# A change to a kernel

A Trainium2 kernel in Tile. Each change is traced through the code before it is run; then its result is given, and at the end why.

## The inputs

From the reference program:

~~~python
D_MODEL = 1024
BATCH = 1
SEQ = 256
DEPTH = 1
ROPE_THETA = 10000.0
NORM_EPS = 1e-6
GN_EPS = 1e-5
RET_HEADS = 4
RET_DK = 64
RET_DV = 128
RET_CHUNK = 128
NSA_HEADS = 8
NSA_KV_HEADS = 2
NSA_DK = 64
NSA_GROUP = NSA_HEADS // NSA_KV_HEADS
CMP_BLOCK = 32
CMP_STRIDE = 16
CMP_HID = 256
SLC_BLOCK = 64
SLC_TOPK = 16
SLC_LOCAL = 2
WINDOW = 512
NSA_QBLOCK = 128
SEL_BIG = 1e9
NEG = -1e30
D_RET = RET_HEADS * RET_DV
D_NSA = NSA_HEADS * NSA_DK
D_MIX = D_RET + D_NSA
RET_QK = RET_HEADS * RET_DK
NSA_KV = NSA_KV_HEADS * NSA_DK
NSA_GATES = 3 * NSA_HEADS
SPLITS = [RET_QK, RET_QK, D_RET, D_RET, D_NSA] + [NSA_KV] * 6 + [NSA_GATES]
IN_COLS = sum(SPLITS)
D_FF = 2816
CONV_WIDTH = 3
HGRN_HEADS = 8
HGRN_DK = 128
HGRN_DV = D_MODEL // HGRN_HEADS
HGRN_KEY_WIDTH = HGRN_HEADS * HGRN_DK
HGRN_WIDTH = HGRN_HEADS * HGRN_DV
HGRN_CHUNK = 64
HYENA_WIDTH = D_MODEL
HYENA_SHORT = 3
HYENA_BANDS = 16
HYENA_EMB = 1 + 2 * HYENA_BANDS
HYENA_FILTER_HIDDEN = 64
PEER_HEADS = 8
def setup_inputs(seed=0):
    out = dict(first_inputs(seed))
    for name, value in second_inputs(seed + 1).items():
        if name != "x":
            out[name + "_2"] = value
    return out
def setup_inputs(seed=0):
    import zlib
    import numpy as np
    out = dict(_drawn_inputs(seed))
    spreads = {}
    factors = {'ret_gn_w': 3.49,
     'cmp_k_pos': 46.385,
     'cmp_v_pos': 5.25,
     'norm_mix_post': 3.033,
     'norm_ffn_pre': 3.095,
     'norm_ffn_post': 4.147,
     'norm_mix_g_2': 7.52,
     'hgrn_lb_logits_2': 8.0,
     'hgrn_norm_g_2': 41.799,
     'hyena_conv_b_2': 31.188,
     'filt_w1_2': 3.268,
     'filt_b1_2': 8.0,
     'filt_freq1_2': 8.0,
     'filt_w2_2': 3.158,
     'filt_b2_2': 8.0,
     'filt_freq2_2': 8.0,
     'filt_w3_2': 2.987,
     'filt_decay_2': 8.0,
     'norm_ffn_g_2': 50.008,
     'norm_final_g_2': 22.667}
    for name, (base, spread) in spreads.items():
        noise = np.random.default_rng([zlib.crc32(name.encode()), seed]).standard_normal(out[name].shape)
        drawn = base * np.exp(spread * noise) if base else spread * noise
        out[name] = __import__('jax').numpy.asarray(drawn.astype(out[name].dtype))
    for name, factor in factors.items():
        out[name] = (out[name] * factor).astype(out[name].dtype)
    return out
~~~

## The kernel

This version passes the check below. Parts that the changes do not touch are left out, as marked.

~~~python
import math
from contextlib import ExitStack
import numpy as np
import concourse.bass as bass
import concourse.tile as tile
from concourse import mybir
from concourse._compat import with_exitstack
import concourse._compat as _compat
def _warn_once_fixed(msg, *args, **kwargs):
    kwargs.pop("level", None)
    pass
_compat.warn_once_per_call_stack = _warn_once_fixed
_compat.log.warn_once_per_call_stack = _warn_once_fixed
try:
    import concourse.bass as _b
    _b.log.warn_once_per_call_stack = _warn_once_fixed
except Exception:
    pass
F32 = mybir.dt.float32
F32R = mybir.dt.float32r
BF = mybir.dt.bfloat16
I32 = mybir.dt.int32
U32 = mybir.dt.uint32
AF = mybir.ActivationFunctionType
OP = mybir.AluOpType
AX = mybir.AxisListType
PS = bass.MemoryType.PSUM
T = 256
D = 1024
NEG = -1e30
# ... lines 31 to 40 left out
    def rope(pos):
        ang = (pos.astype(f)[None, :] * inv[(p % 32)][:, None]).astype(f)
        return np.cos(ang).astype(f), (np.sin(ang) * sign[:, None]).astype(f)
# ... lines 44 to 105 left out
    def pack_a(w, cols):
        wc = w[:, np.concatenate(cols)].reshape(8, 128, len(cols), 128)
        return np.ascontiguousarray(wc.transpose(2, 1, 0, 3)).reshape(len(cols), 128, 1024)
    def pack_b(w):
        k, n = w.shape
        wc = w.reshape(k // 256, 2, 128, n // 512, 512)
        return np.ascontiguousarray(wc.transpose(3, 0, 2, 1, 4)).reshape(n // 512, k // 256, 128, 1024)
# ... lines 113 to 172 left out
def tile_block(ctx: ExitStack, tc: tile.TileContext, a, out):
    nc = tc.nc
    E = ctx.enter_context
    cons = E(tc.tile_pool(name="cons", bufs=1))
    wp = E(tc.tile_pool(name="wp", bufs=1))
    hpool = E(tc.tile_pool(name="hT", bufs=1))
    xst = ExitStack()
    act = xst.enter_context(tc.tile_pool(name="act", bufs=1))
    psum = E(tc.tile_pool(name="psum", bufs=1, space=PS))
    NRAW, NHI = 4, 3
    def pmm(shape, dt=F32):
        return psum.tile(shape, dt, name="mm", bufs=4)
    def pax(shape, dt=F32):
        return psum.tile(shape, dt, name="ax", bufs=4)
    ident = cons.tile([128, 128], F32, name="ident")
    mhalf = cons.tile([128, 8], F32, name="mhalf")
    nc.vector.memset(mhalf, -0.5)
    def f32(ap):
        return ap.bitcast(F32)
    sides = []
    def pump(n):
        while n > 0 and sides:
            try:
                next(sides[0])
                n -= 1
            except StopIteration:
                sides.pop(0)
    def beside(gen):
        sides.append(gen)
        return gen
    def finish(gen):
        while gen in sides:
            pump(1)
    def flush():
        pump(1 << 30)
    def zipped(*gens):
        gens = list(gens)
        while gens:
            for g in list(gens):
                try:
                    yield next(g)
                except StopIteration:
                    gens.remove(g)
    cnt = [0]
    def chunk(src, n=1024, pool_lo=0.0, gate=None):
        r = wp.tile([128, n], F32, name="wraw", bufs=NRAW)
        nc.sync.dma_start(r, src)
        hi = wp.tile([128, n], F32R, name="whi", bufs=NHI)
        if gate is not None:
            nc.vector.tensor_copy(hi[:, 0:1], gate[0][:, 0:1])
        nc.scalar.activation(hi, r, AF.Copy)
        lo = wp.tile([128, n], F32R, name="wlo", bufs=3)
        if gate is not None:
            nc.vector.tensor_copy(lo[:, 0:1], gate[1][:, 0:1])
        cnt[0] += 1
        eng = nc.gpsimd if (cnt[0] * pool_lo) % 1.0 + pool_lo >= 1.0 else nc.vector
        eng.tensor_tensor(lo, r, f32(hi), OP.subtract)
        return hi, lo
    def split(hi, lo, src):
        nc.scalar.activation(hi, src, AF.Copy)
        nc.vector.tensor_tensor(lo, src, f32(hi), OP.subtract)
    def lin_a(ps, w, xs, pool=None):
        (wh, wl), (xh, xl) = w, xs
        for k in range(8):
            s = slice(k * 128, k * 128 + 128)
            nc.tensor.matmul(ps, wh[:, s], xh[:, k, :], start=(k == 0), stop=False)
            nc.tensor.matmul(ps, wh[:, s], xl[:, k, :], start=False, stop=False)
        for k in range(8):
            s = slice(k * 128, k * 128 + 128)
            nc.tensor.matmul(ps, wl[:, s], xh[:, k, :], start=False, stop=(k == 7))
    def lin_b(ps2, w, xs, k0, nk, first, last, n=512, tiles=(0, 1)):
        (wh, wl), (xh, xl) = w, xs
        for i in tiles:
            ti = slice(i * 128, i * 128 + 128)
            for q, (wt, xt) in enumerate(((wh, xh), (wh, xl), (wl, xh))):
                for k in range(nk):
                    nc.tensor.matmul(ps2[i], xt[:, k0 + k, ti], wt[:, k * n:(k + 1) * n],
                                     start=(first and q == 0 and k == 0),
                                     stop=(last and q == 2 and k == nk - 1))
    def bcast_row(name):
        src = a[name]
        t = act.tile([128, D], F32, name="nw", bufs=2)
        nc.sync.dma_start(t, bass.AP(tensor=src.tensor, offset=src.offset, ap=[[0, 128], [1, D]]))
        return t
    def rstd_of(ss, n, scale, eps):
        nc.vector.tensor_scalar(ss, ss, scale, eps, op0=OP.mult, op1=OP.add)
        r = cons.tile([128, n], F32, name="rstd", bufs=4)
        nc.gpsimd.tensor_tensor(r, ss, mhalf[:, :n], OP.pow)
        return r
    junk = act.tile([128, D], BF, name="junk")
    def rstd_sum(ss):
        nc.vector.tensor_tensor(ss[:, 0:1], ss[:, 0:1], ss[:, 1:2], OP.add)
        return rstd_of(ss[:, 0:1], 1, 1.0 / D, 1e-6)
    def square_sum(ss, h, src):
        nc.scalar.activation(junk[:, :512], src, AF.Square, accum_out=ss[:, h:h + 1])
    def half(h):
        return slice(h * 512, h * 512 + 512)
    class Norm:
        def __init__(self, x, nw):
            self.x, self.nw = x, nw
            self.hi = hpool.tile([128, 8, T], F32R, name="hThi", bufs=1)
            self.lo = hpool.tile([128, 8, T], F32R, name="hTlo", bufs=1)
            self.ss, self.xw, self.dg = {}, {}, {}
        def square(self, i, h):
            if i not in self.ss:
                self.ss[i] = cons.tile([128, 2], F32, name="ss", bufs=4)
            square_sum(self.ss[i], h, self.x[:, i, half(h)])
        def weigh(self, i):
            self.xw[i] = act.tile([128, D], F32, name="xn", bufs=2)
            for h in range(2):
                nc.vector.tensor_tensor(self.xw[i][:, half(h)], self.x[:, i, half(h)], self.nw[:, half(h)], OP.mult)
        def ready(self, i):
            r = rstd_sum(self.ss[i])
            self.dg[i] = act.tile([128, 128], F32, name="diag", bufs=2)
            nc.vector.tensor_scalar(self.dg[i], ident, r, None, op0=OP.mult)
        def turn(self, i):
            ti = slice(i * 128, i * 128 + 128)
            for h in range(2):
                p = pax([128, 4, 128])
                for k in range(4):
                    kk = h * 4 + k
                    nc.tensor.matmul(p[:, k, :], self.xw[i][:, kk * 128:kk * 128 + 128], self.dg[i],
                                     start=True, stop=True)
                split(self.hi[:, h * 4:h * 4 + 4, ti], self.lo[:, h * 4:h * 4 + 4, ti], p)
    class Post:
        def __init__(self, x, nw, norm):
            self.x, self.nw, self.norm = x, nw, norm
            self.ss, self.y = {}, {}
        def piece(self, i, h, ps):
            if i not in self.ss:
                self.ss[i] = cons.tile([128, 2], F32, name="ssp", bufs=2)
                self.y[i] = act.tile([128, D], F32, name="xn", bufs=2)
            square_sum(self.ss[i], h, ps)
            nc.vector.tensor_tensor(self.y[i][:, half(h)], ps, self.nw[:, half(h)], OP.mult)
        def finish(self, i):
            r = rstd_sum(self.ss[i])
            for h in range(2):
                xh = self.x[:, i, half(h)]
                nc.vector.scalar_tensor_tensor(xh, self.y[i][:, half(h)], r, xh, op0=OP.mult, op1=OP.add)
                self.norm.square(i, h)
            self.norm.weigh(i)
            self.norm.ready(i)
    drm = E(tc.tile_pool(name="dram", bufs=1, space=bass.MemoryType.DRAM))
    kfd = drm.tile([8, 128, 512], F32, name="kfd")
    abs_, dftws = [], []
    def filters(fp):
        dftw = fp.tile([128, 2, 2, 128], F32, name="dftw")
        nc.sync.dma_start(dftw, a["dft"][:, 0:512].rearrange("p (c i f) -> p c i f", c=2, i=2))
        dftws.append(dftw)
        tcol = fp.tile([128, 4], F32, name="ftcol")
        nc.sync.dma_start(tcol, a["tcol"])
        fvec = fp.tile([64, 4], F32, name="fvec")
        nc.sync.dma_start(fvec, a["fvec"])
        fw1 = fp.tile([33, 64], F32, name="fw1")
        nc.sync.dma_start(fw1, a["fw1"])
        fw2 = fp.tile([64, 64], F32, name="fw2")
        nc.sync.dma_start(fw2, a["fw2"])
        zT = fp.tile([33, T], F32, name="zT")
        nc.sync.dma_start(zT, a["zT"])
        hid = zT
        for l, wt in enumerate((fw1, fw2)):
            p = pax([128, T])
            nc.tensor.matmul(p[:64], wt, hid, start=True, stop=True)
            y = fp.tile([64, T], F32, name="siny")
            nc.vector.tensor_scalar(y, p[:64], fvec[:, 2 * l:2 * l + 1], fvec[:, 2 * l + 1:2 * l + 2],
                                    op0=OP.add, op1=OP.mult)
            n = fp.tile([64, T], F32, name="sinn", bufs=1)
# ... lines 340 to 347 left out
            hid = fp.tile([64, T], F32, name=f"fhid{l}")
# ... lines 349 to 351 left out
        for j in range(8):
            w3 = fp.tile([64, 2, 128], F32, name="fw3", bufs=2)
            nc.sync.dma_start(w3, a["fw3"][j].rearrange("p (d c) -> p d c", d=2))
            dec = fp.tile([128, 2, 128], F32, name="fdec", bufs=2)
# ... lines 356 to 360 left out
            win = fp.tile([128, 2, 2, 128], F32, name="fwin", bufs=1)
            for i in range(2):
                nc.tensor.matmul(pf[:, i], fhid[:, i * 128:i * 128 + 128], w3, start=True, stop=True)
                nc.scalar.activation(win[:, i], dec, AF.Exp, scale=tcol[:, i:i + 1])
            w4, p4 = (t.rearrange("p i d c -> p (i d) c") for t in (win, pf))
            nc.vector.tensor_tensor(w4[:, 1:4], p4[:, 1:4], w4[:, 1:4], OP.mult)
            nc.vector.scalar_tensor_tensor(w4[:, 0], p4[:, 0], tcol[:, 2:3], w4[:, 0], op0=OP.mult, op1=OP.mult)
            ab = fp.tile([128, 2, 2, 128], F32, name="fab", bufs=4)
            nc.gpsimd.tensor_tensor(ab[:, 0], win[:, :, 1], win[:, :, 0], OP.add)
            nc.gpsimd.tensor_tensor(ab[:, 1], win[:, :, 1], win[:, :, 0], OP.subtract)
            abs_.append(ab)
            yield
    def spectra(fp):
        for j in range(8):
# ... lines 375 to 379 left out
            od = fp.tile([128, 2, 2, 128], F32, name="fod", bufs=2)
            nc.scalar.activation(od, pk, AF.Copy)
            kf = fp.tile([128, 2, 2, 128], F32, name="fkf", bufs=1)
            nc.gpsimd.tensor_tensor(kf[:, 0], od[:, 0], od[:, 1], OP.add)
            nc.gpsimd.tensor_tensor(kf[:, 1], od[:, 0], od[:, 1], OP.subtract)
            nc.sync.dma_start(kfd[j], kf.rearrange("p a b c -> p (a b c)"))
            yield
    warm = act.tile([128, 512], BF, name="nw", bufs=2)
    nc.gpsimd.memset(warm, 0.0)
    wps = pax([128, 512])
    for _ in range(16):
        nc.tensor.matmul(wps, warm[:, :128], warm, start=True, stop=True)
    x = act.tile([128, 2, D], F32, name="x", bufs=1)
# ... lines 393 to 410 left out
    fpool = fst.enter_context(tc.tile_pool(name="filt", bufs=1))
    filt, specs = filters(fpool), spectra(fpool)
    def way_out(src, nk, xT, post, ahead, aside):
        for hf in range(2):
            pp = [pmm([128, 512]) for _ in range(2)]
            n = nk - hf * NHI
            for c in range(n):
                w = ahead.pop(0) if ahead else chunk(src[hf, c])
                lin_b(pp, w, xT, c * 2, 2, c == 0, c == nk - 1)
                aside(hf, c)
            if hf == 0:
                for i in range(2):
                    post.piece(i, 0, pp[i])
        flush()
        ws = [(c, chunk(src[1, c])) for c in range(n, nk)]
        for i in range(2):
# ... lines 427 to 430 left out
    def turned(nrm):
        next(specs)
        nrm.turn(0)
        for _ in range(3):
            next(specs)
        nrm.turn(1)
        return nrm.hi, nrm.lo
    b1 = ExitStack()
    pool = b1.enter_context(tc.tile_pool(name="b1", bufs=1))
    rope = pool.tile([128, 672], F32, name="rope")
    perm, cosT, sinT = rope[:, 0:128], rope[:, 128:384], rope[:, 384:640]
    ccos, csin = rope[:, 640:656], rope[:, 656:672]
    decay = pool.tile([128, 4, T], F32, name="decay")
    nsac = pool.tile([128, 232], F32, name="nsac")
# ... lines 445 to 447 left out
    cmask = pool.tile([128, 128], BF, name="cmask")
    identb = pool.tile([128, 128], BF, name="identb")
    gnw = pool.tile([128, 4], F32, name="gnw")
    qk = pool.tile([128, 10, T], F32, name="qk")
    silT = pool.tile([128, 4, T], F32, name="silT")
    vb = pool.tile([128, 2, 768], F32, name="vb")
    gate = pool.tile([128, 2, 24], F32, name="gate")
    mixT = (pool.tile([128, 8, T], F32R, name="mixhi"), pool.tile([128, 8, T], F32R, name="mixlo"))
    kc = pool.tile([128, 2, 128], F32, name="kc")
    nc.gpsimd.memset(kc, 0.0)
    vch = pool.tile([128, 8, 64], F32, name="vch")
    flat = {}
    for s in "kv":
        pos = pool.tile([128, 2, 16], F32, name=f"pos{s}")
        fl = pool.tile([128, 16, 2, 16], F32, name=f"flat{s}")
        nc.gpsimd.memset(fl, 0.0)
        flat[s] = (fl, pos)
    def tables():
        nc.sync.dma_start(rope, a["rope"])
        yield
        nc.sync.dma_start(decay, a["decay"].rearrange("p (h t) -> p h t", h=4))
        nc.sync.dma_start(nsac, a["nsa"])
        nc.sync.dma_start(gnw, a["gnw"])
        for s in "kv":
            nc.sync.dma_start(flat[s][1], a[f"c{s}pos"].rearrange("p (b j) -> p b j", b=2))
        nc.vector.tensor_copy(identb, ident)
        nc.vector.tensor_copy(cmask, nsac[:, 0:128])
        yield
    def rope_to(dst, src_ps, n, cos, sin, scale=1.0):
        q = pool.tile([128, T], F32, name="qraw", bufs=2)
        nc.scalar.activation(q[:, :n], src_ps, AF.Copy, scale=scale)
        late.append((rope_rest, (dst, q, n, cos, sin)))
    def catch_up():
        while late:
            f, args = late.pop(0)
            f(*args)
    late = []
    def rope_rest(dst, q, n, cos, sin):
        p2 = pax([128, T])
        nc.tensor.matmul(p2[:, :n], perm, q[:, :n], start=True, stop=True)
        t1 = pool.tile([128, T], F32, name="rt1", bufs=2)
        nc.gpsimd.tensor_tensor(t1[:, :n], q[:, :n], cos, OP.mult)
        t2 = pool.tile([128, T], F32, name="rt2", bufs=2)
        nc.vector.tensor_tensor(t2[:, :n], p2[:, :n], sin, OP.mult)
        nc.vector.tensor_tensor(dst, t1[:, :n], t2[:, :n], OP.add)
    def proj_v():
        pv = [[pmm([128, 512]) for _ in range(2)] for _ in range(2)]
        for k in range(8):
            wh, wl = pre[k] if k < 2 else chunk(a["wb1"][k], 792)
            for i in range(2):
                ti = slice(i * 128, i * 128 + 128)
# ... lines 499 to 502 left out
            if k > 2:
                pump(1)
        for i in range(2):
            nc.scalar.activation(gate[:, i, :], pv[i][1][:, 256:280], AF.Sigmoid)
            nc.vector.tensor_copy(vb[:, i, 0:512], pv[i][0])
            nc.vector.tensor_copy(vb[:, i, 512:768], pv[i][1][:, 0:256])
    def proj(j, bank=pmm):
        w = chunk(a["wa1"][j])
        ps = bank([128, T])
        lin_a(ps, w, hT)
        catch_up()
        if j < 10:
            rope_to(qk[:, j, :], ps, T, cosT, sinT, 0.125 if 4 <= j < 8 else 1.0)
        elif j < 12:
            fl, pos = flat["kv"[j - 10]]
            v = ps.rearrange("p (n a b) -> p a n b", a=8, b=2)
            for g in range(2):
                gs_ = slice(g * 64, g * 64 + 64)
                for par in range(2):
                    for half in range(2):
                        hs = slice(half * 8, half * 8 + 8)
                        nc.vector.tensor_tensor(
                            fl[par * 64:par * 64 + 64, hs, g, 0:15], v[gs_, :, half:half + 15, par],
                            pos[gs_, par, hs].unsqueeze(2).to_broadcast([64, 8, 15]), OP.add)
        else:
            h = j - 12
            nc.scalar.activation(decay[:, h, :], ps, AF.Copy)
            nc.vector.tensor_scalar(silT[:, h, :], ps, gnw[:, h:h + 1], None, op0=OP.mult)
    def compress():
        hidT, w2 = {}, {}
        for s in "kv":
            fl, pos = flat[s]
            ph = pax([128, 256])
            for c in range(4):
                w1 = wp.tile([128, 4, 256], F32, name="wraw", bufs=NRAW)
                nc.sync.dma_start(w1, a[f"c{s}w1"][c].rearrange("p (j n) -> p j n", j=4))
                for jj in range(4):
                    nc.tensor.matmul(ph[jj * 32:jj * 32 + 32], fl[:, c * 4 + jj].rearrange("p g n -> p (g n)"),
                                     w1[:, jj, :], start=(c == 0), stop=(c == 3))
                yield
            part = pool.tile([128, 256], F32, name="hidp")
            nc.scalar.activation(part, ph, AF.Copy)
            yield
            pt = pax([128, 2, 32])
            for c in range(2):
                nc.tensor.matmul(pt[:, c, :], part[:, c * 128:c * 128 + 128], stack, start=True, stop=True)
            hidT[s] = pool.tile([128, 2, 2, 16], F32, name=f"hidT{s}")
            nc.scalar.activation(hidT[s].rearrange("p c g n -> p c (g n)"), pt, AF.Gelu_apprx_tanh)
            w2[s] = pool.tile([128, 2, 64], F32, name=f"w2{s}")
# ... lines 552 to 558 left out
        ct = pool.tile([128, 2, 16], F32, name="ct")
        st = pool.tile([128, 2, 16], F32, name="st")
        nc.gpsimd.tensor_copy(ct, ccos.unsqueeze(1).to_broadcast([128, 2, 16]))
        nc.gpsimd.tensor_copy(st, csin.unsqueeze(1).to_broadcast([128, 2, 16]))
        fl2 = lambda t: t.rearrange("p g n -> p (g n)")
        rope_to(kc[:, :, 0:16], pk.rearrange("p (g n) -> p g n", g=2), 32, ct, st)
# ... lines 565 to 567 left out
        hv4 = pool.tile([128, 2, 2, 4, 16], F32, name="hv4")
# ... lines 569 to 576 left out
    ROWS = (slice(0, 64), slice(64, 128))
    def retain():
        s0 = pool.tile([128, 4, T], F32, name="rs0")
        s1 = pool.tile([128, 4, 128], F32, name="t2k", bufs=2)
        for dst, t0, n in ((s0, 0, T), (s1, 128, 128)):
# ... lines 582 to 586 left out
            for hh in range(2):
                nc.vector.tensor_tensor(dst[:, hh::2, :], p[hh], decay[:, hh::2, 0:n], OP.mult)
            yield
        for i in range(2):
# ... lines 591 to 597 left out
            mu = pool.tile([128, 4], F32, name="mu", bufs=2)
            nc.vector.tensor_reduce(mu, po, AX.X, OP.add)
            nc.vector.tensor_scalar(mu, mu, 1.0 / 128, None, op0=OP.mult)
            cen = pool.tile([128, 4, 128], F32, name="cen", bufs=2)
            nc.vector.tensor_tensor(cen, po, mu.unsqueeze(2).to_broadcast([128, 4, 128]), OP.subtract)
            sq = pool.tile([128, 4, 128], F32, name="t2k", bufs=2)
            nc.scalar.activation(sq, cen, AF.Square)
            va = pool.tile([128, 4], F32, name="va", bufs=2)
# ... lines 606 to 610 left out
    def retain_out():
        for _ in range(4):
            yield
        for i in range(2):
            pt = pax([128, 4, 128])
            for h in range(4):
                nc.tensor.transpose(pt[:, h, :], ret[i][:, h, :], ident)
            ti = slice(i * 128, i * 128 + 128)
            y = pool.tile([128, 4, 128], F32, name="t2k", bufs=2)
            nc.vector.tensor_tensor(y, pt, silT[:, :, ti], OP.mult)
            split(mixT[0][:, 0:4, ti], mixT[1][:, 0:4, ti], y)
            yield
    ecs, pcTs, pOs, sms, PTs = {}, {}, {}, {}, {}
    def attend_cmp(i, bank=pax):
        ti = slice(i * 128, i * 128 + 128)
        ec = pool.tile([128, 8, 16], F32, name="ec", bufs=2)
        pc = [bank([128, 4, 128]) for _ in range(2)]
        for b in range(4):
            for g, q in enumerate(ROWS):
                nc.tensor.matmul(pc[g][:, b, :], qk[q, 4 + b, ti], kc[q, g, :], start=True, stop=True)
        for g in range(2):
            nc.vector.tensor_tensor(ec[:, g * 4:g * 4 + 4], pc[g][:, :, 0:16],
                                    nvalid[:, i].unsqueeze(1).to_broadcast([128, 4, 16]), OP.add)
        yield
        cm = pool.tile([128, 8], F32, name="cm", bufs=2)
        nc.vector.tensor_reduce(cm, ec, AX.X, OP.max)
        nc.vector.tensor_tensor(ec, ec, cm.unsqueeze(2).to_broadcast([128, 8, 16]), OP.subtract)
        nc.scalar.activation(ec, ec, AF.Exp)
        nc.vector.tensor_tensor(ec, ec, valid[:, i].unsqueeze(1).to_broadcast([128, 8, 16]), OP.mult)
        nc.vector.tensor_reduce(cm, ec, AX.X, OP.add)
        nc.vector.tensor_scalar(cm, cm, 1e-30, None, op0=OP.max)
        nc.vector.reciprocal(cm, cm)
        nc.vector.tensor_tensor(cm, cm, gate[:, i, 0:8], OP.mult)
        nc.vector.tensor_tensor(ec, ec, cm.unsqueeze(2).to_broadcast([128, 8, 16]), OP.mult)
        ecs[i] = ec
        yield
    def turn_cmp(i):
        ec = ecs[i]
        pct = pax([128, 128])
        nc.tensor.transpose(pct, ec.rearrange("p h n -> p (h n)"), ident)
        pcTs[i] = pool.tile([128, 128], F32, name="pcT", bufs=2)
        nc.vector.tensor_copy(pcTs[i], pct)
        yield
    def scores(i, bp):
        ti = slice(i * 128, i * 128 + 128)
        n = (i + 1) * 128
        if bp == 0:
            sms[i] = [pool.tile([128, 2, 4, 2], F32, name=nm_, bufs=2) for nm_ in ("sm", "nm")]
        sm, nm = sms[i]
        PT = pool.tile([128, 2, 2, 2, T], F32, name="P", bufs=2)
        PTs[i, bp] = PT
        bs = slice(bp * 2, bp * 2 + 2)
        for bb in range(2):
            b = bp * 2 + bb
            ps = [pax([128, 2, T]) for _ in range(2)]
            for g, q in enumerate(ROWS):
                nc.tensor.matmul(ps[g][:, :, :n], qk[q, 4 + b, ti], qk[q, 8:10, 0:n], start=True, stop=False)
            for p in ps:
                nc.tensor.matmul(p[:, :, n - 128:n], identb, cmask.unsqueeze(1).to_broadcast([128, 2, 128]),
                                 start=False, stop=True)
            for g, p in enumerate(ps):
                nc.vector.tensor_reduce(nm[:, g, b, :], p[:, :, :n], AX.X, OP.max, negate=True)
                for j in range(2):
                    nc.scalar.activation(PT[:, g, bb, j, :n], p[:, j, :n], AF.Exp, bias=nm[:, g, b, j:j + 1],
                                         accum_out=sm[:, g, b, j:j + 1])
                yield
        nc.vector.tensor_scalar(sm[:, :, bs], sm[:, :, bs], 1e-30, None, op0=OP.max)
        nc.vector.reciprocal(sm[:, :, bs], sm[:, :, bs])
        nc.vector.tensor_tensor(
            sm[:, :, bs], sm[:, :, bs],
            gate[:, i, 8:24].rearrange("p (j g b) -> p g b j", j=2, g=2)[:, :, bs], OP.mult)
        for j in range(2):
            for bb in range(2):
                for g in range(2):
                    ph, r = PT[:, g, bb, j, :n], sm[:, g, bp * 2 + bb, j:j + 1]
                    if g:
                        nc.scalar.activation(ph, ph, AF.Copy, scale=r)
                    else:
                        nc.vector.tensor_scalar(ph, ph, r, None, op0=OP.mult)
        yield
    def values(i, bp, bank=pmm):
        ti = slice(i * 128, i * 128 + 128)
        PT = PTs[i, bp]
        if bp == 0:
            pOs[i] = pmm([128, 4, 128])
        pO = pOs[i]
        bs = slice(bp * 2, bp * 2 + 2)
        units = [(j, s) for j in range(2) for s in range(i + 1)]
        prev = None
        for u in range(len(units) + 1):
            cur = None
            if u < len(units):
                j, s = units[u]
                p = bank([128, 2, 2, 128])
                for g in range(2):
                    for bb in range(2):
                        nc.tensor.transpose(p[:, g, bb, :], PT[:, g, bb, j, s * 128:s * 128 + 128], ident)
                tt = pool.tile([128, 2, 2, 128], F32, name="PTt", bufs=2)
                if u % 2 == 0:
                    nc.scalar.activation(tt, p, AF.Copy)
                else:
                    nc.vector.tensor_copy(tt, p)
                cur = (j, s, tt)
            if prev:
                j, s, tt = prev
                c0 = 512 + j * 128
                for g, q in enumerate(ROWS):
                    nc.tensor.matmul(pO[q, bs, :], vb[:, s, c0 + g * 64:c0 + g * 64 + 64], tt[:, g],
                                     start=(u == 1), stop=False)
            prev = cur
            yield
        for b in range(bp * 2, bp * 2 + 2):
            for g, q in enumerate(ROWS):
                nc.tensor.matmul(pO[q, b, :], vch[:, g * 4 + b, :], pcTs[i], start=False, stop=(b % 2 == 1))
        if bp == 1:
            split(mixT[0][:, 4:8, ti], mixT[1][:, 4:8, ti], pO)
        yield
    beside(tables())
    proj_v()
    flush()
    proj(10, pax)
    proj(11, pax)
    beside(compress())
    for j in (0, 2, 1, 3):
        proj(j)
        pump(2)
    catch_up()
    beside(retain())
    for j in (8, 9, 4, 5, 6, 7):
        proj(j)
        pump(3)
        if j in (8, 4):
            next(filt)
    flush()
    proj(12)
    proj(13)
    next(filt)
    for group, j in ((zipped(attend_cmp(0), attend_cmp(1, pmm), scores(0, 0)), 14),
                     (zipped(scores(0, 1), values(0, 0), turn_cmp(0), turn_cmp(1)), 15),
                     (zipped(scores(1, 0), values(0, 1)), 0),
                     (zipped(scores(1, 1), values(1, 0), retain_out()), 0)):
        beside(group)
        if j == 14:
            flush()
            proj(j, pax)
        elif j == 15:
            pump(6)
            next(filt)
            flush()
            proj(j, pax)
            nc.scalar.activation(decay, decay, AF.Sigmoid)
            nc.gpsimd.tensor_tensor(silT, silT, decay, OP.mult)
        else:
            flush()
            next(filt)
    ahead = [chunk(a["wo1"][0, 0]), chunk(a["wo1"][0, 1])]
    nw = bcast_row("norm_mix_post")
    beside(values(1, 1, pax))
    nrm = Norm(x, bcast_row("norm_ffn_pre"))
    post = Post(x, nw, nrm)
    def aside(hf, c):
        if hf == 0:
            pump(3)
            if c == 1:
                flush()
    way_out(a["wo1"], 4, mixT, post, ahead, aside)
    b1.close()
    hT = turned(nrm)
    with tc.tile_pool(name="ffn", bufs=1) as pool:
        cw = pool.tile([128, 44, 3], F32, name="cw")
        nc.sync.dma_start(cw, a["fconv"].rearrange("p (b k) -> p b k", k=3))
        gT = (pool.tile([128, 22, T], F32R, name="ghi"), pool.tile([128, 22, T], F32R, name="glo"))
        for j in range(22):
            ys = []
            for s in range(2):
                b = 2 * j + s
                w = chunk(a["wup"][b], pool_lo=0.4 if b >= 4 else 0.0, gate=nrm.dg if b == 0 else None)
                ps = pmm([128, T])
                lin_a(ps, w, hT)
                y = pool.tile([128, T], F32, name="y", bufs=4)
                nc.scalar.activation(y, ps, AF.Copy, scale=cw[:, b, 2:3])
                nc.vector.scalar_tensor_tensor(y[:, 1:], ps[:, :T - 1], cw[:, b, 1:2], y[:, 1:],
                                               op0=OP.mult, op1=OP.add)
# ... lines 794 to 796 left out
            gl = pool.tile([128, T], F32, name="gl", bufs=1)
            nc.scalar.activation(gl, ys[0], AF.Gelu_apprx_tanh)
            gv = pool.tile([128, T], F32, name="gv", bufs=2)
            nc.vector.tensor_tensor(gv, gl, ys[1], OP.mult)
            split(gT[0][:, j, :], gT[1][:, j, :], gv)
        beside(filt)
        nw = bcast_row("norm_ffn_post")
        nrm = Norm(x, bcast_row("norm_mix_g_2"))
        way_out(a["wdn"], 11, gT, Post(x, nw, nrm), [], lambda hf, c: pump(c % 2))
    hT = turned(nrm)
    fst.close()
    mx = ExitStack()
    pool = mx.enter_context(tc.tile_pool(name="mix", bufs=1))
    dft = pool.tile([128, 2, 2, 2, 128], F32, name="dft")
    nc.sync.dma_start(dft, a["dft"].rearrange("p (d c i f) -> p d c i f", d=2, c=2, i=2))
    yaT = (pool.tile([128, 8, T], F32R, name="yahi"), pool.tile([128, 8, T], F32R, name="yalo"))
    ybT = (pool.tile([128, 8, T], F32R, name="ybhi"), pool.tile([128, 8, T], F32R, name="yblo"))
    small = pool.tile([128, 128], F32, name="small")
# ... lines 815 to 819 left out
    lbl = pool.tile([128, 2, 8], F32, name="lbl")
    nc.sync.dma_start(lbl, a["lbl"].rearrange("p (r h) -> p r h", r=2))
    lb = pool.tile([128, 2, 8], F32, name="lb")
    lm = pool.tile([128, 8], F32, name="lm")
# ... lines 824 to 831 left out
    hp = hg.enter_context(tc.tile_pool(name="hgrn", bufs=1))
    lvm = hp.tile([128, 2, 5, 16], BF, name="lvm")
    lt = hp.tile([128, 160], F32, name="lt")
    nc.sync.dma_start(lt, a["lvmask"])
    nc.vector.tensor_copy(lvm.rearrange("p d l t -> p (d l t)"), lt)
    S = hp.tile([128, 2, 4, 128], F32, name="S")
    Sd = hp.tile([128, 2, 4, 32], F32, name="Sd")
    S_x = [hp.tile([128, 4, 128], F32, name=f"Sx{dr}") for dr in range(2)]
    def gated(dst, ps, n):
        sg = hp.tile([128, 512], F32, name="hsg", bufs=2)
        nc.scalar.activation(sg[:, :n], ps, AF.Sigmoid)
        nc.vector.tensor_tensor(dst, ps, sg[:, :n], OP.mult)
    def tree(q, fk):
        QA = [hp.tile([128, 4, T], F32, name=f"QA{dr}") for dr in range(2)]
        TT = [hp.tile([128, 4, T], F32, name=f"TT{dr}") for dr in range(2)]
        KB, Tm, off = [k for _, k in fk], [f for f, _ in fk], [0, 0]
        tiles = [(i, h) for i in range(2) for h in range(4)]
        nc.gpsimd.tensor_tensor(TT[0], KB[0], KB[1], OP.add)
        for dr in range(2):
            nc.vector.tensor_tensor(QA[dr], q, Tm[dr], OP.mult)
        yield
        def within(p, k, x):
            for i, h in tiles:
                for b in range(4):
                    t = slice(i * 128 + b * 32, i * 128 + b * 32 + 32)
                    nc.tensor.matmul(p[b * 32:b * 32 + 32, i, h, :], k[:, h, t], x[:, h, t], start=True, stop=True)
        p = pax([128, 2, 4, 32])
        within(p, TT[0], q)
        nc.scalar.activation(Sd, p, AF.Copy)
        yield
        for l in range(8):
            m = 1 << l
            if l < 5:
# ... lines 865 to 867 left out
                for dr in range(2):
# ... lines 869 to 871 left out
                    nc.vector.copy_predicated(sub(Sd), msk.unsqueeze(1).to_broadcast([128, 8, nb, m]), sub(p[:, dr]))
            elif l < 7:
                p = pax([128, 2, 4, m])
                nb = 128 // m
# ... lines 876 to 880 left out
                for b in range(nb):
                    c = b ^ 1
                    nc.scalar.activation(S[b * m:b * m + m, :, :, c * m:c * m + m], p[b * m:b * m + m], AF.Copy)
            else:
                for dr in range(2):
                    p = pax([128, 4, 128])
                    st, sq = slice(dr * 128, dr * 128 + 128), slice(128 - dr * 128, 256 - dr * 128)
                    for h in range(4):
                        nc.tensor.matmul(p[:, h, :], KB[dr][:, h, st], QA[dr][:, h, sq], start=True, stop=True)
                    nc.scalar.activation(S_x[dr], p, AF.Copy)
                for b in range(4):
                    c = slice(b * 32, b * 32 + 32)
                    nc.gpsimd.tensor_copy(S[c, :, :, c], Sd[c])
                yield
                return
# ... lines 896 to 910 left out
    def outs(gq, i, vt, og):
# ... lines 912 to 918 left out
        sq = hp.tile([128, 4, 128], F32, name="hsg", bufs=2)
        nc.scalar.activation(sq, po, AF.Square)
        va = hp.tile([128, 4], F32, name="ova", bufs=2)
        nc.vector.tensor_reduce(va, sq, AX.X, OP.add)
        r = rstd_of(va, 4, 1.0 / 128, 1e-6)
        on = hp.tile([128, 4, 128], F32, name="on", bufs=2)
# ... lines 925 to 931 left out
        hi, lo = (t[:, gq * 4:gq * 4 + 4, ti] for t in yaT)
        nc.scalar.activation(hi, pt, AF.Copy, scale=hng)
        nc.vector.scalar_tensor_tensor(lo, pt, hng, f32(hi), op0=OP.mult, op1=OP.subtract)
        yield
    hg_state = {}
    def hgrn_proj(gq, kind):
        if kind == 0:
            hg_state["q"], hg_state["fk"] = hp.tile([128, 4, T], F32, name="hq", bufs=1), []
        else:
            hg_state["fk"].append((hp.tile([128, 4, T], F32, name=f"hf{kind - 1}", bufs=1),
                                   hp.tile([128, 4, T], F32, name=f"hk{kind - 1}", bufs=1)))
        for h in range(4):
            hd = gq * 4 + h
            b = gq * 12 + kind * 4 + h
            w = chunk(a["wa2"][b], gate=nrm.dg if b == 0 else None)
            ps = pmm([128, T])
            lin_a(ps, w, hT)
            if kind == 0:
                gated(hg_state["q"][:, h, :], ps, T)
            else:
                F, KB = hg_state["fk"][kind - 1]
                sp = hp.tile([128, 512], F32, name="hsg", bufs=2)
                nc.scalar.activation(sp[:, :T], ps, AF.Sigmoid)
                nc.scalar.activation(sp[:, T:], ps, AF.Sigmoid, scale=-1.0)
                nc.scalar.activation(F[:, h, :], sp[:, :T], AF.Identity, scale=lb[:, 1, hd:hd + 1],
                                     bias=lb[:, 0, hd:hd + 1])
                nc.scalar.activation(KB[:, h, :], sp[:, T:], AF.Copy, scale=lb[:, 1, hd:hd + 1])
            pump(2)
    def hgrn_values(gq):
        vt = hp.tile([128, 2, 512], F32, name="hv", bufs=1)
        og = hp.tile([128, 2, 512], F32, name="hog", bufs=1)
        for which in range(2):
            pp = [pmm([128, 512]) for _ in range(2)]
            for c in range(4):
                w = chunk(a["wb2"][which * 2 + gq, c])
                lin_b(pp, w, hT, c * 2, 2, c == 0, c == 3)
                pump(1)
            for i in range(2):
                if which == 0:
                    nc.scalar.activation(vt[:, i, :], pp[i], AF.Copy)
                else:
                    gated(og[:, i, :], pp[i], 512)
        return vt, og
    gt = [[act.tile([128, D], F32, name=nm, bufs=2) for _ in range(2)] for nm in ("nw", "xn")]
    def gates(gi):
        for hf in range(2):
            pp = [pmm([128, 512]) for _ in range(2)]
            for c in range(4):
                w = chunk(a["wb2"][4 + gi * 2 + hf, c])
                lin_b(pp, w, hT, c * 2, 2, c == 0, c == 3)
                pump(1)
            for i in range(2):
                nc.scalar.activation(gt[gi][i][:, half(hf)], pp[i], AF.Sigmoid)
    def hyena(j, xs):
        split2 = lambda t: t.rearrange("p (s a) -> p a s", a=2)
        u = pool.tile([128, 2, 128], F32, name="hu", bufs=2)
# ... lines 988 to 996 left out
        ut = pool.tile([128, 2, 128], F32, name="hut", bufs=1)
        nc.scalar.activation(ut, pt, AF.Copy)
        yield
        if outs_:
# ... lines 1001 to 1006 left out
        od = pool.tile([128, 2, 128], F32, name="hod", bufs=1)
        nc.scalar.activation(od, pu[:, 1], AF.Copy)
        X = pool.tile([128, 2, 2, 128], F32, name="hb", bufs=3)
        nc.vector.tensor_tensor(X[:, 0], pu[:, 0], od, OP.add)
        nc.vector.tensor_tensor(X[:, 1], pu[:, 0], od, OP.subtract)
        t1 = pool.tile([128, 2, 2, 128], F32, name="hb", bufs=3)
        t2 = pool.tile([128, 2, 2, 128], F32, name="hb", bufs=3)
# ... lines 1014 to 1016 left out
        Y = pool.tile([128, 2, 2, 128], F32, name="hb", bufs=3)
        nc.vector.tensor_tensor(Y[:, :, 0], t1[:, :, 0], t1[:, :, 1], OP.subtract)
        nc.vector.tensor_tensor(Y[:, :, 1], t2[:, :, 0], t2[:, :, 1], OP.add)
        Z = pool.tile([128, 2, 2, 128], F32, name="hb", bufs=3)
# ... lines 1021 to 1027 left out
    def load_kf(j):
        kf = pool.tile([128, 2, 2, 128], F32, name="kf", bufs=2)
        nc.sync.dma_start(kf.rearrange("p a b c -> p (a b c)"), kfd[j])
        return kf
    def hyena_out():
        split2 = lambda t: t.rearrange("p (s a) -> p a s", a=2)
        j, xs, u, Z = outs_.pop(0)
        py = pax([128, 2, 128])
        for i in range(2):
            for ri in range(2):
                nc.tensor.matmul(py[:, i, :], Z[:, i, ri, :], dft[:, 1, ri, i, :], start=(ri == 0), stop=(ri == 1))
        y = pool.tile([128, T], F32, name="hyy", bufs=1)
        nc.vector.scalar_tensor_tensor(u, u, hbias[:, j:j + 1], py, op0=OP.mult, op1=OP.add)
        nc.vector.tensor_tensor(split2(y), u, split2(xs[0]), OP.mult)
        split(ybT[0][:, j, :], ybT[1][:, j, :], y)
    def hyena_proj(j):
# ... lines 1044 to 1046 left out
        for s in range(3):
            w = chunk(a["wa2"][24 + 3 * j + s])
            ps = pmm([128, T])
            lin_a(ps, w, hT)
            pump(2)
            y = pool.tile([128, T], F32, name=f"hy{s}", bufs=3 if s == 0 else 2)
            cw = hconv[:, j, s]
            nc.scalar.activation(y, ps, AF.Identity, scale=cw[:, 1:2], bias=cw[:, 3:4])
            nc.vector.scalar_tensor_tensor(y[:, 1:], ps[:, :T - 1], cw[:, 0:1], y[:, 1:], op0=OP.mult, op1=OP.add)
            nc.vector.scalar_tensor_tensor(y[:, :T - 1], ps[:, 1:], cw[:, 2:3], y[:, :T - 1], op0=OP.mult, op1=OP.add)
            xs.append(y)
        hy_gens.append(beside(hyena(j, xs)))
    hy_gens = []
    vo = {}
# ... lines 1061 to 1065 left out
    hyena_proj(2)
    tree_ = beside(tree(hg_state["q"], hg_state["fk"]))
    vo[0] = hgrn_values(0)
    beside(zipped(*(outs(0, i, *vo[0]) for i in range(2))))
    gates(0)
    hgrn_proj(1, 0)
# ... lines 1072 to 1075 left out
    hyena_proj(4)
    flush()
    tree_ = beside(tree(hg_state["q"], hg_state["fk"]))
    vo[1] = hgrn_values(1)
    beside(zipped(*(outs(1, i, *vo[1]) for i in range(2))))
    gates(1)
    hyena_proj(5)
    hyena_proj(6)
    hyena_proj(7)
    flush()
    hyena_out()
    hg.close()
    with tc.tile_pool(name="mrg", bufs=1) as mp:
        mT = (mp.tile([128, 8, T], F32R, name="mThi"), mp.tile([128, 8, T], F32R, name="mTlo"))
        for hf in range(2):
            hs = slice(hf * 512, hf * 512 + 512)
            pp = {}
            for bi, (wn, yT) in enumerate((("w_branch_a_2", yaT), ("w_branch_b_2", ybT))):
                pp[bi] = [pmm([128, 512]) for _ in range(2)]
                for c in range(4):
                    w = chunk(a[wn][hf, c])
# ... lines 1097 to 1129 left out
    pc = E(tc.tile_pool(name="peer", bufs=1))
    iota = pc.tile([128, 128, 4], BF, name="iota")
    nc.gpsimd.iota(iota, pattern=[[1, 128], [0, 4]], base=0, channel_multiplier=0, allow_small_or_imprecise_dtypes=True)
    iota1 = pc.tile([128, 128], BF, name="iota1")
    nc.gpsimd.iota(iota1, pattern=[[1, 128]], base=0, channel_multiplier=0, allow_small_or_imprecise_dtypes=True)
    i1T = pc.tile([128, T, 4], BF, name="i1T")
    i2T = pc.tile([128, T], BF, name="i2T")
    gT = pc.tile([128, 3, T], BF, name="gTt")
    NG0 = 48
    gs = [None, None]
    g0 = E(tc.tile_pool(name="gs0", bufs=1))
    gs[0] = g0.tile([128, NG0, T], F32, name="gs0")
    def gs_of(i1):
        return gs[0][:, i1, :] if i1 < NG0 else gs[1][:, i1 - NG0, :]
    def halves(b):
        r = [(0, min(b, NG0), 0)]
        if b > NG0:
            r.append((0, b - NG0, 1))
        return r
    def rests(b):
        return [(b - NG0, 128 - NG0, 1)] if b < 128 else []
    CAND = [(0, 1, 16), (1, 1, 8), (2, 1, 5), (3, 1, 4), (4, 1, 3), (5, 3, 2), (8, 8, 1)]
    NCD = 50
    tk = ExitStack()
    tp = tk.enter_context(tc.tile_pool(name="topk", bufs=1))
    subk = tp.tile([128, 16, 128], F32, name="subk")
    nc.sync.dma_start(subk, a["subk"].rearrange("p (h n) -> p h n", h=16))
    rows = tp.tile([128, 3, 16, 8], BF, name="rows")
# ... lines 1158 to 1162 left out
    xz = [tp.tile([128, 2, 17, 8], BF, name=f"xz{i}") for i in range(2)]
    for i in range(2):
        nc.gpsimd.memset(xz[i][:, :, 0], 0.0)
    s16 = [tp.tile([128, 8, 2, 16], F32, name=f"s16{i}") for i in range(2)]
    x16 = [tp.tile([128, 8, 2, 16], U32, name=f"x16{i}") for i in range(2)]
    def first_tops(z, sc):
        h, pp_ = z // 2, z % 2
        for r in range(2):
            for i in range(2):
                v8, x8 = s16[i][:, h, pp_, r * 8:r * 8 + 8], x16[i][:, h, pp_, r * 8:r * 8 + 8]
                nc.vector.max(v8, sc[:, i, :])
                nc.vector.max_index(x8, v8, sc[:, i, :])
                if r == 0:
                    nc.vector.match_replace(sc[:, i, :], v8, sc[:, i, :], -3.0e38)
    def key_scores(z, qh):
        p = pax([128, 2, 128])
        for i in range(2):
            nc.tensor.matmul(p[:, i, :], qh[:, i * 128:i * 128 + 128], subk[:, z, :], start=True, stop=True)
        sc = tp.tile([128, 2, 128], F32, name="sc", bufs=3)
        nc.scalar.activation(sc, p, AF.Copy)
        first_tops(z, sc)
    qhs = []
    for z in range(16):
# ... lines 1186 to 1190 left out
        qh = tp.tile([128, T], F32, name="qh", bufs=2)
        nc.scalar.activation(qh, ps, AF.Copy)
        qhs.append(qh)
    def topk():
# ... lines 1195 to 1199 left out
        def total(dst, mark, w):
            m = tp.tile(steps, BF, name="sums", bufs=2)
            nc.vector.tensor_tensor(m, mark, w.unsqueeze(2).to_broadcast(steps), OP.mult)
            n = 8
            while n > 1:
                m2 = tp.tile([128, n, 16, 8], BF, name=f"sums{n}")
                mm = m.rearrange("p (n two) k h -> p n two k h", two=2)
                nc.vector.tensor_tensor(m2, mm[:, :, 0], mm[:, :, 1], OP.add)
                m, n = m2, n // 2
            nc.vector.tensor_tensor(dst, m[:, 0], m[:, 1], OP.add)
        for i in range(2):
            cs = tp.tile([128, 8, NCD], F32, name="cs")
# ... lines 1212 to 1220 left out
            ts = tp.tile([128, 8, 16], F32, name="ts", bufs=2)
            px = tp.tile([128, 8, 16], U32, name="px")
# ... lines 1223 to 1231 left out
            sx = tp.tile([128, 8, 16], F32, name="sx", bufs=2)
            nc.vector.tensor_tensor(sx, ts, ts[:, :, 0].unsqueeze(2).to_broadcast([128, 8, 16]), OP.subtract)
            pb = tp.tile([128, 16, 8], BF, name="pb")
            nc.vector.tensor_copy(pb, px.rearrange("p h k -> p k h"))
            nc.vector.tensor_copy(xz[i][:, :, 1:], x16[i].rearrange("p h s k -> p s k h"))
            dx = tp.tile([128, 2, 16, 8], BF, name="dx")
            nc.vector.tensor_tensor(dx, xz[i][:, :, 1:], xz[i][:, :, :16], OP.subtract)
            yield
            fi = tp.tile([128, 2, 16, 8], F32, name="fi", bufs=2)
            mark = tp.tile(steps, BF, name="mark", bufs=2)
# ... lines 1242 to 1244 left out
            start = tp.tile([128, 16, 8], BF, name="start")
# ... lines 1246 to 1250 left out
            mark = tp.tile(steps, BF, name="mark", bufs=2)
# ... lines 1252 to 1257 left out
            sm = tp.tile([128, 8], F32, name="smx")
            sk = tp.tile([128, 16, 8], F32, name="sk", bufs=2)
# ... lines 1260 to 1265 left out
        for i in range(2):
# ... lines 1267 to 1274 left out
            rest = tp.tile([128, 128], F32, name="grest")
# ... lines 1276 to 1283 left out
    def u_blocks(b0, n, per):
        for i1 in range(b0, b0 + n):
# ... lines 1286 to 1289 left out
            if t:
                gl = oh[0].tile([128, T], F32, name="gl", bufs=1)
# ... lines 1292 to 1299 left out
    def weigh():
        def prep(t0):
# ... lines 1302 to 1305 left out
            o1 = oh[0].tile([128, 2, 4, 128], BF, name="o1", bufs=2)
# ... lines 1307 to 1309 left out
            o2 = oh[0].tile([128, 3, 2, 128, 4], BF, name="o2", bufs=2)
# ... lines 1311 to 1336 left out
    def v_blocks(last):
        def terms(i1):
            aa = oh[0].tile([128, 2, T], F32R, name="aa", tag="o1", bufs=2)
            ah, al = aa[:, 0], aa[:, 1]
            split(ah, al, gs_of(i1))
            wh, wl = chunk(a["pv"][i1])
            return (wh, ah), (wh, al), (wl, ah)
        def add(i, hf, wt, at, stop=False):
            nc.tensor.matmul(acc[i][hf], at[:, i * 128:i * 128 + 128], wt[:, hf * 512:hf * 512 + 512],
                             start=False, stop=stop)
# ... lines 1347 to 1361 left out
    g1 = E(tc.tile_pool(name="gs1", bufs=1))
    gs[1] = g1.tile([128, 128 - NG0, T], F32, name="gs1")
    oh[0] = E(tc.tile_pool(name="oh", bufs=1))
# ... lines 1365 to 1367 left out
    ys = [oh[0].tile([128, 1536], F32, name="o2", bufs=2) for _ in range(2)]
# ... lines 1369 to 1372 left out
    ss = cons.tile([128, 2, 2], F32, name="ssf")
    sq = oh[0].tile([128, 512], BF, name="gl", bufs=1)
    def last(i, hf):
        hs, y = slice(hf * 512, hf * 512 + 512), ys[i]
        nc.scalar.activation(sq, acc[i][hf], AF.Square, accum_out=ss[:, i, hf:hf + 1])
        nc.vector.tensor_tensor(y[:, hs], acc[i][hf], nwf[hf], OP.mult)
        if hf == 0:
            return
        nc.vector.tensor_tensor(ss[:, i, 0:1], ss[:, i, 0:1], ss[:, i, 1:2], OP.add)
        r = rstd_of(ss[:, i, 0:1], 1, 1.0 / D, 1e-6)
        nc.vector.tensor_scalar(y[:, :512], y[:, :512], r, None, op0=OP.mult)
        nc.scalar.activation(y[:, 512:D], y[:, 512:D], AF.Copy, scale=r)
        for h, eng in ((0, nc.sync), (1, nc.scalar)):
            eng.dma_start(out[i * 128:i * 128 + 128, h * 512:h * 512 + 512], y[:, h * 512:h * 512 + 512])
    v_blocks(last)
def kernel(**inputs):
# ... lines 1389 to 1394 left out
    for name, v in prepare(inputs).items():
        v = np.ascontiguousarray(v)
        arrays[f"in_{name}_dram"] = v
        aps[name] = nc.dram_tensor(f"in_{name}_dram", v.shape, _mybir.dt.from_np(v.dtype), kind="ExternalInput").ap()
    out = nc.dram_tensor("out_0_dram", (T, D), _mybir.dt.float32, kind="ExternalOutput").ap()
# ... lines 1400 to 1404 left out
~~~

## The check

Each version is built for the chip and then run in the instruction-level simulator with its race detector on. The run must end, and the outputs must be finite and agree with the reference within bounds. A version can fail by a data race, a semaphore race, a deadlock, NaN or inf, wrong values, a read of memory that it has not written, or a refusal by the build. The simulator fills memory that was never written with NaN and refuses most reads of bytes that still belong to an earlier tile. Tile gives a tile its slot at its first write; tiles of one tag take their slots in the order in which the code first writes them, while other ready work may be reordered; a deadlock over slots is found when the kernel is built.

## Change 1, to the kernel above

~~~diff
--- before.py
+++ after.py
@@ -609,8 +609,6 @@
             ret.append(cen)
             yield
     def retain_out():
-        for _ in range(4):
-            yield
         for i in range(2):
             pt = pax([128, 4, 128])
             for h in range(4):
@@ -742,27 +740,26 @@
         if j in (8, 4):
             next(filt)
     flush()
+    next(filt)
+    beside(zipped(attend_cmp(0), attend_cmp(1, pmm), scores(0, 0)))
+    flush()
     proj(12)
+    next(filt)
     proj(13)
+    beside(zipped(scores(0, 1), values(0, 0), turn_cmp(0), turn_cmp(1)))
+    flush()
     next(filt)
-    for group, j in ((zipped(attend_cmp(0), attend_cmp(1, pmm), scores(0, 0)), 14),
-                     (zipped(scores(0, 1), values(0, 0), turn_cmp(0), turn_cmp(1)), 15),
-                     (zipped(scores(1, 0), values(0, 1)), 0),
-                     (zipped(scores(1, 1), values(1, 0), retain_out()), 0)):
-        beside(group)
-        if j == 14:
-            flush()
-            proj(j, pax)
-        elif j == 15:
-            pump(6)
-            next(filt)
-            flush()
-            proj(j, pax)
-            nc.scalar.activation(decay, decay, AF.Sigmoid)
-            nc.gpsimd.tensor_tensor(silT, silT, decay, OP.mult)
-        else:
-            flush()
-            next(filt)
+    proj(14)
+    beside(zipped(scores(1, 0), values(0, 1)))
+    flush()
+    next(filt)
+    proj(15)
+    nc.scalar.activation(decay, decay, AF.Sigmoid)
+    nc.gpsimd.tensor_tensor(silT, silT, decay, OP.mult)
+    beside(zipped(scores(1, 1), values(1, 0)))
+    flush()
+    beside(retain_out())
+    flush()
     ahead = [chunk(a["wo1"][0, 0]), chunk(a["wo1"][0, 1])]
     nw = bcast_row("norm_mix_post")
     beside(values(1, 1, pax))
~~~

### Trace

1. The diff, hunk by hunk.
- `retain_out` loses its four leading `yield`s; it touches tag `ax` (PSUM), `t2k`, `silT`, `mixT[...][:, 0:4]`.
- After the loop over `(8, 9, 4, 5, 6, 7)` and its `flush()`, a `next(filt)` and the group `attend_cmp(0)`, `attend_cmp(1, pmm)`, `scores(0, 0)` now run before `proj(12)`. They touch `qk`, `kc`, `gate`, `ec`, `P`, `sm`, `nm`, and tags `ax` and `mm`.
- `proj(12)`, `next(filt)`, `proj(13)`, then the group `scores(0, 1)`, `values(0, 0)`, `turn_cmp(0)`, `turn_cmp(1)`.
- `next(filt)`, `proj(14)`, the group `scores(1, 0)`, `values(0, 1)`, `next(filt)`, `proj(15)`; both projections now use the default `pmm` instead of `pax`.
- The sigmoid on `decay` and the product into `silT`, then `scores(1, 1)`, `values(1, 0)`, then `retain_out()` alone.

2. Does the number of `next(filt)` calls change? Before: two in the loop (`if j in (8, 4)`), one after `proj(13)`, one in the `j == 15` branch, and two in the `else` branch, so six. After: two in the loop, one before the first group, one after `proj(12)`, one after the second group, one after the third, so six. `fab` has `bufs=4` and `turned` draws four `next(specs)`. Four printed bodies plus two yields in unseen lines of `filters` would fit six; those lines are left out. The same six precede `turned(nrm)` either way, so the count closes equal.

3. `retain_out` reads `ret[i]`, filled by `retain` (`ret.append(cen)`). `retain` is fully drained by the `flush()` after the projection loop. It reads `silT[:, :, ti]` for all four heads; `silT[:, h, :]` is written by `proj(12)` to `proj(15)` with h = 0 to 3, and the product `nc.gpsimd.tensor_tensor(silT, silT, decay, OP.mult)` precedes `beside(retain_out())`. The four yields only delayed issue. Nothing is lost there.

4. `decay` is used twice: first as the table in `retain` (`decay[:, hh::2, 0:n]`), then overwritten by `nc.scalar.activation(decay[:, h, :], ps, AF.Copy)` in `proj`. `retain` is traced before `proj(12)` in both versions, so Tile sees the reads first and orders the overwrite after them. Closed by the `flush()` ahead of the new lines.

5. PSUM slots, tag `mm`, four of them. The first group takes two for `attend_cmp(1, pmm)`, released after the `ec` additions. `proj(12)` and `proj(13)` take one each. `values(0, 0)` takes `pOs[0]`, held until the `split` in `values(0, 1)`; its `bank` tiles are short-lived. `proj(14)` sits between these two with `pOs[0]` held, leaving three slots. `proj(15)` runs after `pOs[0]` is split. `pOs[1]` is held into `way_out` exactly as before, where two `mm` tiles are needed from the remaining three. No cycle appears.

6. Tag `ax`: `attend_cmp(0)` takes two and `scores(0, 0)` takes two per `bb`. Each is read by the instructions that follow in the same generator and then free. The group itself is the old one, so this closes with the readers printed in `attend_cmp` and `scores`.

7. Now the moved reads: who writes what the first group reads? `attend_cmp(0)` runs `for b in range(4)` with `nc.tensor.matmul(pc[g][:, b, :], qk[q, 4 + b, ti], kc[q, g, :], ...)`. It therefore reads `qk` rows 4, 5, 6 and 7, for b = 0, 1, 2, 3, tokens 0:128; `attend_cmp(1, pmm)` reads the same rows for tokens 128:256.

8. The write of `qk[:, j, :]` is not in `proj(j)` itself. `proj` calls `rope_to(qk[:, j, :], ps, ...)`, which only copies the projection to `qraw` and does `late.append((rope_rest, (dst, q, n, cos, sin)))`. The write is the last line of `rope_rest`: `nc.vector.tensor_tensor(dst, t1[:, :n], t2[:, :n], OP.add)`, traced only when `catch_up()` pops the entry.

9. Running the loop by hand. `proj(8)`: `catch_up()` finds nothing from the earlier four, since an explicit `catch_up()` came before; it then appends row 8. `proj(9)` catches up row 8 and appends row 9. Row 9 is written by `proj(4)` at the latest, `proj(5)` writes row 4, `proj(6)` writes row 5, `proj(7)` writes row 6. At the end of `proj(7)` the list holds row 7.

10. Does anything before the first group empty the list? `pump(3)` and `flush()` only advance `sides`. The next item, `next(filt)`, is the filter generator, and `flush()` on the group runs `attend_cmp` and `scores`, both printed in full with no `catch_up()`. Printed callers of `catch_up` are `proj` and the one line before `beside(retain())`. Before the change `proj(12)` stood here, and its `catch_up()` after `lin_a` wrote row 7 ahead of `attend_cmp`. After the change `proj(12)` comes behind the group.

11. Could an unseen line rescue it? Parts of `compress`, `retain` and `filters` are left out. `compress` starts with eight pumps in the four-projection loop and gets up to eighteen more in the next; its own deferred write of `kc` is caught by a `proj` at the latest if it ends before `proj(7)`, which its unseen yields do not prove. Nothing printed there drains row 7, and the explicit `catch_up()` in front of `beside(retain())` shows that `retain` relies on its caller. No such rescue is visible.

12. What does the early read see? Tile takes dependencies in traced order: a matmul on `qk[q, 7, ti]` traced before the row's only write has no producer to wait for, and the later `rope_rest` becomes a write after a read. So the order is fixed and no race arises: the matmul is first. `qk` has its slot from row 0's write, and row 7's bytes have never been written by this tile. They hold the simulator's NaN fill, or bytes of an earlier tile; both are reads of memory not written for `qk`. If execution continued, NaN would spread through `ec`, `pcT` and `mixT`.

13. Remaining places. `scores(0, 0)` reads rows 4, 5, 8, 9, all written. `scores(0, 1)` reads row 7 after `proj(12)`, so it is sound. `turn_cmp` reads `ecs`, poisoned by then.

14. Weighing: slots, filter count, `decay` and `silT` close. One fault is certain on every schedule: the b = 3 matmul of `attend_cmp` reads `qk[:, 7]` while its rotation still sits in `late`. The forecast is a read of unwritten memory, met at that matmul before any NaN reaches an output; a report of NaN is the nearest alternative.

Verdict before the run: it reads memory that it has not written, or goes out of bounds (chance of passing: 4 in 100).

### Result

The version read memory that it had not written, or went out of bounds.

~~~text
RuntimeError: Attempt to read data for sbuf tensor qk_180 (id: 34) accessed memory that's uninitialized
~~~

## Trying a fix

Steps 8 to 10 of the trace found this fault: the tensor `qk_180` of the message is the tile `qk`, and the unwritten bytes are row 7, still deferred in `late` when `attend_cmp` runs. The repair must trace that `rope_rest` first; a `catch_up()` ahead of the group does so.

~~~diff
--- before.py
+++ after.py
@@ -742,4 +742,5 @@
     flush()
     next(filt)
+    catch_up()
     beside(zipped(attend_cmp(0), attend_cmp(1, pmm), scores(0, 0)))
     flush()
~~~

`catch_up()` writes row 7 from its `qraw` tile before the first group; `perm`, `cosT` and `sinT` are loaded, and one short `ax` tile is added where none is held by the drained generators. Any deferred write of `kc` would be drained as well. `proj(12)` then finds the list empty. What remains is a hidden fault in the reordered slots or in left-out lines, such as the yields of `filters`; the count of six draws is unchanged. Chance of passing: 88 in 100.

The patched version passed the check.

The run confirms that tracing row 7's `rope_rest` before the first group is enough; a chip was not run. The patch cures the fault and keeps every line of the change. The same call also drains any pending write of `kc`, and no other place needs mending.

## Why change 1 failed

The rule comes from the code: `rope_to` defers the write of its destination to the next `catch_up()`, so a reader must be traced after the drain of the last row it needs. In the kernel before the change `proj(12)` stood ahead of the first group, and its `catch_up()` gave that order.

A chip would compute wrong values too (not run): the code issues the read before the row's only write, so leftover SBUF bytes would enter the compressed scores of two of the eight heads, those of `b = 3` in each group.

The trace in hindsight. The trace named the real cause. Steps 7 to 10 decided it, and their conclusion holds: row 7 is still in `late` when the first group runs. The counts of `next(filt)` (six on each side), of pumps (eight plus eighteen) and the rows of `scores(0, 0)` hold on a recount. Step 2's fit of yields and step 11's view of `compress`, `retain` and `filters` rested on left-out lines. The failing run settles step 11 for row 7: nothing unseen drained it. It settles step 12's alternative as well: the bytes were uninitialized. Whether the write of `kc` was also pending in the failing version stays open, since `kc` is cleared by a memset and would not raise this message; in the patched version the added `catch_up()` would drain it if it were. The patched version passed, so the slot and filter counts that the trace closed hid no second fault that the check finds.

To carry over. When calls are reordered in a kernel that defers writes to a list, find which later call drains the list, and check that every moved reader still comes after the drain of the last entry it needs.
